# A change to a kernel

A Trainium2 kernel in raw Bass. Each change is traced through the code before it is run; then its result is given, and at the end why.

## The inputs

From the reference program:

~~~python
D_MODEL = 1024
BATCH = 1
SEQ = 1024
DEPTH = 1
DEC_BATCH = 8
DEC_SEQ = 8
PAST_LEN = 2048
PAGE_SIZE = 128
D_ATTN = D_MODEL // 2
D_CONV = D_MODEL - D_ATTN
HEAD_DIM = 64
N_HEADS = D_ATTN // HEAD_DIM
N_KV_HEADS = 2
KV_DIM = N_KV_HEADS * HEAD_DIM
WINDOW = 128
BLOCK = 128
CONV_WIDTH = 31
CONV_GROUPS = 8
MEM_LEN = 256
MEM_HEADS = 4
MEM_HEAD_DIM = D_MODEL // MEM_HEADS
N_GROUPS = 4
EXPERTS_PER_GROUP = 8
N_EXPERTS = N_GROUPS * EXPERTS_PER_GROUP
TOP_K = 2
D_EXPERT = D_MODEL // 4
D_IN = D_ATTN + 2 * KV_DIM + 2 * D_CONV
EPS = 1e-6
NEG_INF = -1e30
kernel_name = 'hymba_swa_conformer_hmoe_step'
~~~

The reference program's inputs, by name, type and shape:

~~~text
x_prompt: float32 [1, 1024, 1024]
x_sample: float32 [8, 8, 1024]
cache_swa_k: float32 [1, 8, 128, 2, 64]
cache_swa_v: float32 [1, 8, 128, 2, 64]
state_conv: float32 [1, 8, 30, 512]
cache_mem_k: float32 [1, 8, 256, 4, 256]
cache_mem_v: float32 [1, 8, 256, 4, 256]
mem_prompt: float32 [1, 256, 1024]
norm_mix_g: float32 [1, 1024]
w_in: float32 [1, 1024, 1792]
q_norm_g: float32 [1, 64]
k_norm_g: float32 [1, 64]
attn_sinks: float32 [1, 8]
conv_dw_w: float32 [1, 31, 512]
conv_dw_b: float32 [1, 512]
conv_ln_g: float32 [1, 512]
conv_ln_b: float32 [1, 512]
w_out: float32 [1, 1024, 1024]
norm_xa_g: float32 [1, 1024]
norm_mem_g: float32 [1, 1024]
w_mq: float32 [1, 1024, 1024]
w_mk: float32 [1, 1024, 1024]
w_mv: float32 [1, 1024, 1024]
mq_norm_g: float32 [1, 256]
mk_norm_g: float32 [1, 256]
w_mo: float32 [1, 1024, 1024]
norm_ffn_g: float32 [1, 1024]
w_router_group: float32 [1, 1024, 4]
b_router_group: float32 [1, 4]
w_router_expert: float32 [1, 1024, 32]
b_router_expert: float32 [1, 32]
w_exp_gate: float32 [1, 32, 1024, 256]
w_exp_up: float32 [1, 32, 1024, 256]
w_exp_down: float32 [1, 32, 256, 1024]
~~~

## The kernel

This version passes the check below. Parts that the changes do not touch are left out, as marked.

~~~python
import numpy as np
import concourse.bass as bass
from concourse import mybir
from contextlib import ExitStack
D = 1024
DC = D // 128
SEQ, DEC_B, DEC_T = 1024, 8, 8
NS = DEC_B * DEC_T
NTOK = SEQ + NS
HEADS, HD, KVH = 8, 64, 2
CONV, TAPS = 512, 31
CC = CONV // 128
# ... lines 13 to 15 left out
NG, EPG = 4, 8
NE, FE = 32, 256
NT = 9
PART = 32
NR = 24
OVER = 28
NSLOT = NR + OVER
NB = NR
EVEN = (NB + 1) // 2
POS = 256
# ... lines 26 to 36 left out
COLUMNS = [((3, 4, 0, 2), (2, 5, 0, 2)), ((2, 6, 0, 2), (3, 6, 0, 2)), ((1, 7, 0, 2), (3, 2, 0, 2)), ((3, 5, 0, 2), (0, 0, 0, 2)),
# ... lines 38 to 42 left out
BLOCKS = [0, 20, 1, 21, 22, 15, 11, 16, 2, 7, 3, 13, 14, 12, 23, 8, 4, 9, 19, 17, 18, 5, 10, 6]
FIRST = [rank_of(*b[0][0:2]) for b in COLUMNS]
SECOND = [rank_of(*b[1][0:2]) for b in COLUMNS if len(b) == 2]
FAR = [rank_of(0, 0), rank_of(0, 1)]
# ... lines 47 to 52 stand in the diff
          ("iota", POS), ("tri33", 33), ("tok", NT), ("thr", 8), ("o16", OVER)]
CAT = {}
# ... lines 55 to 72 left out
    rows = []
# ... lines 74 to 90 left out
    put("sel", np.tile(np.array(FIRST + SECOND + FAR, np.float32)[None, :], (128, 1)))
# ... lines 92 to 94 left out
def rows_of(s):
    return NS if s == 0 else 128
def weight_plan():
    need, uses = [], {}
    for n, at in enumerate(BLOCKS):
# ... lines 100 to 103 left out
    def place(w, u):
        slot[w] = u
        count[u] += 1
        landed[w] = count[u]
# ... lines 108 to 118 left out
def build(nc, i, o):
# ... lines 120 to 123 left out
    X = mybir.AxisListType.X
    ctx = ExitStack()
    with ctx:
        def sb(name, cols, dt=f32, rows=128):
# ... lines 128 to 130 left out
        W = sb("W", 38912)
        RIN, ROUT, RMQ, RMO = 0, 14336, 22528, 30720
        G = sb("G", 12800)
        cst = sb("cst", 256)
        ident, meanw = cst[:, 0:128], cst[:, 128:256]
# ... lines 136 to 140 left out
        br_bc = sb("br_bc", 36)
        dwT = sb("dwT", CC * TAPS)
        LG = sb("LG", NT * 36)
        WR = sb("WR", DC * 36)
        gate_1 = sb("gate_1", 1)
        idxs = sb("idxs", 4, i32)
        samp_i = sb("samp_i", NSLOT, i32)
        idx_i = sb("idx_i", NSLOT, i32)
# ... lines 149 to 153 left out
        def view(base, off, *dims):
            n = int(np.prod(dims))
            v = base[:, off:off + n]
            if len(dims) == 2:
                return v.rearrange("p (a b) -> p a b", a=dims[0])
            if len(dims) == 3:
                return v.rearrange("p (a b c) -> p a b c", a=dims[0], b=dims[1])
            if len(dims) == 4:
                return v.rearrange("p (a b c d) -> p a b c d", a=dims[0], b=dims[1], c=dims[2])
            return v
# ... lines 164 to 183 left out
        S = view(W, RMO, HEADS, 256)
# ... lines 185 to 214 left out
        Z3 = view(W, ROUT + 3072, D)
        H3 = view(W, ROUT + 4096, DC, 128)
# ... lines 217 to 228 left out
        def rc(name):
            lo = CAT[name][0] - CAT["tri"][0]
            return RC[:, lo:lo + CAT[name][1] - CAT[name][0]]
        tri, sel, caps, ones, iota, tri33, tok, thr, o16 = (rc(n) for n in ("tri", "sel", "caps", "ones", "iota", "tri33", "tok", "thr", "o16"))
# ... lines 233 to 239 left out
        RO, RP3, RM, RR, RQ, TABLE = tt(2, NE), tt(2, NE), tt(NE), tt(2, POS), tt(2, 2, NE), view(G, 12288, POS)
        T_EXP, T_GATE, T_FLAG, T_SAMP, T_TOK = tt(NG), tt(3), tt(NR), tt(NR), tt(NR)
        CNT, KEY, GCNT, GRANK, RANK, PERM, PSEL, OWN = tt(NE), tt(NE), tt(NG), tt(NG), tt(NE), tt(NE), tt(NSEL + 2), tt(1)
# ... lines 243 to 245 left out
        RA = view(W, ROUT + 8136, NE)
# ... lines 247 to 252 left out
        R_ROOM = view(G, 9216 - 128, 128)
        R_RANK, R_EXP, R_BASE, R_FL, R_ROW, R_GATE = (rt(2 * NT) for _ in range(6))
        RE2, RG8, RE3, R_EID = rt(2 * NT, NE), rt(2 * NT, 8), rt(OVER, NE), rt(OVER)
        R_TOK, R_FLAG, R_CAP = rt(OVER), rt(OVER), rt(NE)
# ... lines 257 to 262 stand in the diff
        WGU.append(view(W, RMQ, 2, 8192)[:, :, 6144:8192].rearrange("p g (c f) -> p g c f", c=DC))
        WGU.append(view(G, 4096, 2, DC, FE))
        WD = [view(W, a, 2, D) for _, a in SLOT] + [view(W, 12288, 2, D), view(G, 2048, 2, D)]
# ... lines 266 to 271 left out
        B = [ctx.enter_context(nc.psum_tensor(f"bank{k}", [128, 512], f32)) for k in range(8)]
# ... lines 273 to 289 left out
        M = {n: sem(n) for n in """c_in memg_in small_in bc_in win_in wout_in wmq_in wmo_in dist_in wr_in skv_in rconst_in
# ... lines 291 to 303 left out
        AFTER, ALIAS = {}, {}
        for name, (first, count) in {
# ... lines 306 to 349 left out
            "rt_done": ("ln2_done", NT),
            "lg_ready": ("ln3_done", NT),
            "h3_ready": ("ub_sig", NT),
            "r_hot": ("mk_normed", 4),
            "r_rank": ("mkt_done", 4),
            "r_rows": ("mkn_ready", 2),
# ... lines 356 to 361 stand in the diff
            "eid_ready": ("c_in", 16),
            "r_tt": ("skv_in", 80),
            "r_place": ("win_in", 64),
# ... lines 365 to 384 left out
        def bc(ap, n, axis):
            if axis == 2:
                return ap[:, :, None].to_broadcast([ap.shape[0], ap.shape[1], n])
            return ap[:, None, :].to_broadcast([ap.shape[0], n, ap.shape[1]])
# ... lines 389 to 415 left out
        def _(sp):
# ... lines 417 to 443 left out
            wr = view(WR, 0, DC, 36)
# ... lines 445 to 589 left out
        def _(pool):
# ... lines 591 to 643 left out
            def add_block(n):
                at = BLOCKS[n]
                pool.wait_ge(M["yb_readyA"], n + 1)
                pool.wait_ge(M["yb_readyD"], n + 1)
# ... lines 648 to 656 stand in the diff
                    pool.wait_ge(M["zt4_done"], 2 * n + 2)
                    at = BLOCKS[n + 2]
                    gather(idx_i[:, at:at + 1], zg_in[n % 2], ZG[n % 2])
                if n == 3:
                    pool.wait_ge(M["gate_ready"], 1)
# ... lines 662 to 669 left out
            with pool.If(total > 1):
                for n in range(NB - YBUFS, NB):
                    wait_add(pool, n)
                with pool.Fori(1, OVER + 1) as n:
                    pool.tensor_copy(idxs[:, 0:1], idx_i[:, bass.ds(n + (NR - 1), 1)])
                    pool.tensor_copy(idxs[:, 1:2], samp_i[:, bass.ds(n + (NR - 1), 1)])
                    pool.tensor_copy(gate_1[:, :], gate_s[:, bass.ds(n + (NR - 1), 1)]).then_inc(M["idx_copied"], 1)
# ... lines 677 to 688 left out
        def _(pe):
            pe.wait_ge(M["c_in"], 16)
            pe.wait_ge(M["memg_in"], 16)
            pe.transpose(B[6][:, 0:8], STAGE[0:8, :], ident[0:8, 0:8]).then_inc(M["vec_tdone"], 1)
# ... lines 693 to 719 left out
            def ln_variance(s3):
                n3 = rows_of(s3)
# ... lines 722 to 737 left out
            def ln_spread(s3):
                n3 = rows_of(s3)
# ... lines 740 to 782 left out
            for it in range(NT + 2):
# ... lines 784 to 797 left out
                if 0 <= s2 < NT:
# ... lines 799 to 819 left out
                    if s2 == 0:
                        for b in range(DEC_B):
                            rows, at = slice(32 * (b % 4), 32 * (b % 4) + 32), 256 * (b // 4)
                            for kv in range(KVH):
                                part = slice(64 * kv, 64 * kv + 64)
# ... lines 825 to 829 left out
                    else:
                        for j in range(4):
                            for kt in ([0] if s2 >= 2 else []) + [1]:
                                for kv in range(KVH):
                                    part = slice(64 * kv, 64 * kv + 64)
# ... lines 835 to 838 left out
                if 0 <= s3:
                    n3 = rows_of(s3)
# ... lines 841 to 903 left out
                if 0 <= s2 < NT:
# ... lines 905 to 912 left out
                    for k, kt in enumerate(kts):
# ... lines 914 to 917 left out
                        bank = B[2 if s2 == NT - 1 else 4] if k else B[0]
# ... lines 919 to 946 left out
                if 0 <= s2 < NT:
# ... lines 948 to 950 left out
                    if s2 == 0:
                        for part, kv in halves:
                            pe.matmul(B[6][part, 0:4 * NS], VV[0][0:n2, part], pt[0:n2, 1, kv, :], start=True, stop=False, skip_group_check=True)
                        for b in range(DEC_B):
                            cols = slice(32 * b, 32 * b + 32)
# ... lines 956 to 965 left out
            def turn_memory(b):
                pe.wait_ge(mk_in[b % 2], 16 * (b // 2 + 1))
                for mt in range(2):
                    for half, (got, done) in enumerate((("mkbA_ready", "mkb_tA"), ("mkbD_ready", "mkb_tD"))):
                        if b > 2:
                            pe.wait_ge(M[got], AFTER[got] + 2 * (b - 2) + mt - 1)
                        elif mt == 0:
                            pe.wait_ge(M["mk0_ready"], 8)
                        bank = B[(4 if mt == 0 else 0) + half]
                        for c in range(4):
                            k = 4 * half + c
                            mm = pe.transpose(bank[:, c * 128:(c + 1) * 128], MKB[b % 2][:, mt, k * 128:(k + 1) * 128], ident)
# ... lines 978 to 1013 stand in the diff
                if s1 < NT:
# ... lines 1015 to 1018 left out
                    if s1 >= 3:
                        pe.wait_ge(M["h3_ready"], AFTER["h3_ready"] + 2 * (s1 - 2))
                        pe.wait_ge(M["lg_ready"], AFTER["lg_ready"] + s1 - 2)
# ... lines 1022 to 1068 left out
                if 0 <= s2 < NT:
                    pe.wait_ge(M["p2_ready"], AFTER["p2_ready"] + s2 + 1)
                    if s1 >= 3:
                        pe.wait_ge(M["h3_ready"], AFTER["h3_ready"] + 2 * (s1 - 2))
                        pe.wait_ge(M["lg_ready"], AFTER["lg_ready"] + s1 - 2)
# ... lines 1074 to 1109 left out
                if s4 >= 0 and s3 != NT - 1:
                    route_table(s4)
                if 0 <= s3 < NT:
                    n3 = rows_of(s3)
                    pe.wait_ge(M["z3_ready"], AFTER["z3_ready"] + s3 + 1)
# ... lines 1115 to 1126 stand in the diff
                    if s2 == 0:
                        pe.wait_ge(M["wmo_in"], 64)
# ... lines 1129 to 1131 left out
                        for mm in product_pair(lambda c: OT2[:, c, 0:NS], DC, lambda c: [(B[2 + half], w_mo[:, c, 512 * half:512 * half + 512]) for half in range(2)]):
                            mm.then_inc(M["mo_done"], 1)
# ... lines 1134 to 1149 stand in the diff
            place(B[3], 0)
            pe.wait_ge(M["r_tot"], 1)
# ... lines 1152 to 1158 stand in the diff
                    for c in range(4):
                        k = 4 * half + c
                        mm = pe.transpose(B[half][:, c * 128:(c + 1) * 128], ZG[u][:, k * 128:(k + 1) * 128], ident)
                    yield mm
            def tiles_of(n):
                slots = [WSLOT[rank_of(*chunk[0:2])] for chunk in COLUMNS[BLOCKS[n]] for _ in range(chunk[3])]
# ... lines 1165 to 1180 left out
            def expert_step(n):
# ... lines 1182 to 1199 left out
                if n == 2:
                    pe.wait_ge(M["r_ov"], 1)
                    pe.matmul(B[5][:, 320:353], ROV[0:32, :], tri33[0:32, :], start=True, stop=True)
                    pe.matmul(B[5][:, 353:353 + NE], R_ROOM[0:32, :], ident[0:NE, 0:NE], start=True, stop=True).then_inc(M["r_base"], 1)
# ... lines 1204 to 1210 left out
                    pe.wait_ge(M["yb_readyA"], n)
                    pe.wait_ge(M["yb_readyD"], n)
# ... lines 1213 to 1219 stand in the diff
            weights_of(0, wgu_in, 32, [0] * SLOTS)
            gate_up(tiles_of(0), 0).then_inc(M["gu_done"], 1)
# ... lines 1222 to 1246 left out
        def _(act):
            act.wait_ge(M["vec_tdone"], 1)
            act.activation(cvec[:, 0:8], B[6][:, 0:8], ACT.Copy).then_inc(M["vec_ready"], 1)
# ... lines 1250 to 1253 left out
            for m in range(2):
# ... lines 1255 to 1259 left out
                if m == 0:
                    act.wait_ge(M["vec_tdone"], 2)
                    act.activation(cvec[:, 8:NV], B[6][:, 8:NV], ACT.Copy).then_inc(M["vec_ready"], 1)
                    act.activation(view(dwT, 0, CC, TAPS), B[6][:, 64:192].rearrange("p (c t) -> p c t", c=CC)[:, :, 0:TAPS], ACT.Copy).then_inc(M["vec_ready"], 1)
# ... lines 1264 to 1266 left out
                for half in range(2):
                    act.wait_ge(M["mv_done"], 2 * m + half + 1)
                    act.activation(MV[:, m, 512 * half:512 * half + 512], B[4 + half][:, :], ACT.Copy).then_inc(M["mv_ready"], 1)
                act.wait_ge(M["mkt_done"], 2 * m + 1)
                act.activation(MKT[:, 0:4, m * 128:(m + 1) * 128], B[6][:, :].rearrange("p (c t) -> p c t", c=4), ACT.Copy).then_inc(M["mktA_ready"], 1)
# ... lines 1272 to 1280 left out
            def build_diagonals(t0, t1):
                for t in range(t0, t1):
                    for c in range(CC):
                        at = c * TAPS + DVE_TAPS + t
                        act.activation(DIAG[:, t, c, :], ident, ACT.Copy, scale=dwT[:, at:at + 1]).then_inc(M["diag_ready"], 1)
# ... lines 1286 to 1304 left out
            for it in range(NT + 2):
# ... lines 1306 to 1343 left out
                if 0 <= s3:
                    n3 = rows_of(s3)
# ... lines 1346 to 1372 left out
                if s1 < NT:
# ... lines 1374 to 1380 left out
                    if s1 == 0:
                        for half in range(2):
                            act.wait_ge(M["skt_done"], half + 1)
                            act.activation(SKT[:, 4 * half:4 * half + 4, :], B[6 + half][:, :].rearrange("p (b t) -> p b t", b=4), ACT.Copy).then_inc(M["skt_ready"], 1)
# ... lines 1385 to 1392 left out
                if 0 <= s2 < NT:
# ... lines 1394 to 1396 left out
                    for k, kt in enumerate(kts):
# ... lines 1398 to 1401 left out
                        if s2 == 0:
                            act.activation(pt[0:nk, kt, 0, :], B[4 * k][0:nk, 0:256], ACT.Copy).then_inc(M["ptA_ready"], 1)
                        else:
                            bank = B[2 if s2 == NT - 1 else 4] if k else B[0]
                            act.activation(pt[:, kt, 0:4, :], bank[:, :].rearrange("p (h t) -> p h t", h=4), ACT.Copy).then_inc(M["ptA_ready"], 1)
                    if len(kts) == 2:
                        act.wait_ge(M["ptD_done"], seen + 2)
                        if s2 == 0:
                            act.activation(pt[0:n2, 1, 1, :], B[6][0:n2, 0:256], ACT.Copy).then_inc(M["ptA_ready"], 1)
                        else:
                            act.activation(pt[:, 1, 4:8, :], B[6][:, :].rearrange("p (h t) -> p h t", h=4), ACT.Copy).then_inc(M["ptA_ready"], 1)
# ... lines 1413 to 1433 left out
                if 0 <= s2 < NT:
                    act.wait_ge(M["pvA_done"], s2 + 1)
                    act.wait_ge(M["pvD_done"], s2 + 1)
                    if s2 >= 1:
                        act.wait_ge(M["wo_done"], 2 * s2)
                        act.activation(OT, B[6][:, :].rearrange("p (j t) -> p j t", j=4), ACT.Copy).then_inc(M["otA_ready"], 1)
                    else:
                        act.activation(OT[:, :, 0:NS].rearrange("p j (b t) -> p b j t", t=DEC_T),
                                       B[6][:, 0:4 * NS].rearrange("p (b j t) -> p b j t", b=DEC_B, j=4), ACT.Copy).then_inc(M["otA_ready"], 1)
                if it == NT + 1:
                    act.wait_ge(x1_in[1], 16)
                    act.wait_ge(M["ptD_done"], 2 * NT - 1)
# ... lines 1446 to 1452 stand in the diff
                s1, s2, s3, s4 = it, it - 1, it - 2, it - 3
                if 0 <= s4:
                    gate_exp(s4)
                if 0 <= s3 < NT:
                    n3 = rows_of(s3)
                    act.wait_ge(M["x2_ready"], AFTER["x2_ready"] + 2 * s3 + 2)
                    act.activation(SQ2[0:n3, :], XB(s3)[0:n3, :], ACT.Square, accum_out=st[0:n3, 40:41]).then_inc(M["z3_sq"], 1)
                if s2 == 0:
                    for b in range(2, DEC_B):
                        for mt in range(2):
                            act.wait_ge(M["mkb_tA"], AFTER["mkb_tA"] + 2 * b + mt + 1)
                            act.wait_ge(M["mkb_used"], b - 1)
                            act.activation(MKTB[b % 2][:, 0:4, mt * 128:(mt + 1) * 128], B[4 if mt == 0 else 0][:, :].rearrange("p (c t) -> p c t", c=4), ACT.Copy).then_inc(M["mkbA_ready"], 1)
                if 0 <= s2 < NT:
# ... lines 1467 to 1480 left out
                    if s2 == 0:
# ... lines 1482 to 1488 left out
                        act.activation(dst, src, ACT.Copy).then_inc(M["ot2A_ready"], 1)
                    else:
                        act.activation(PT2[:, 0, :, 0:n2], B[0][:, :].rearrange("p (h t) -> p h t", h=4)[:, :, 0:n2], ACT.Copy).then_inc(M["pt2A_ready"], 1)
                        act.wait_ge(M["pv2A_done"], AFTER["pv2A_done"] + s2)
                        act.wait_ge(M["mo_done"], AFTER["mo_done"] + 2 * s2)
                        act.activation(OT2[:, 0:4, 0:n2], B[6][:, :].rearrange("p (c t) -> p c t", c=4)[:, :, 0:n2], ACT.Copy).then_inc(M["ot2A_ready"], 1)
                if 1 <= s1 < NT:
                    n1 = rows_of(s1)
                    act.wait_ge(M["zt_done"], 2 * (s1 + NT + 3))
# ... lines 1498 to 1503 stand in the diff
                    if s3 >= 0:
# ... lines 1505 to 1508 left out
            def expert_step(n):
# ... lines 1510 to 1513 left out
                act.activation(AT[p], B[4 + p][:, 0:256].rearrange("p (c t) -> p c t", c=2), ACT.Copy).then_inc(M["at_ready"], 1)
# ... lines 1515 to 1517 left out
                act.activation(YB[n % YBUFS][:, 0:512], B[6][:, :], ACT.Copy).then_inc(M["yb_readyA"], 1)
# ... lines 1519 to 1522 left out
            with act.If(total > 1):
                with act.Fori(1, OVER + 1) as n:
# ... lines 1525 to 1527 left out
                    act.activation(AT[0], B[4][:, 0:256].rearrange("p (c t) -> p c t", c=2), ACT.Copy).then_inc(M["over_atr"], 1)
                    act.wait_ge(added[0], n * 32 + (ADDS0 - 32))
                    act.wait_ge(M["over_dn"], AFTER["over_dn"] + n * 2 - 1)
                    act.activation(YB[0][:, 0:512], B[6][:, :], ACT.Copy).then_inc(M["over_yA"], 1)
        @block.vector
        def _(dve):
            steps = [0]
            def link(ins):
                steps[0] += 1
                ins.then_inc(M["dve"], 1)
                dve.wait_ge(M["dve"], steps[0])
# ... lines 1539 to 1558 left out
            for m in range(2):
# ... lines 1560 to 1566 left out
                dve.tensor_reduce(st[:, 4:8], Z.rearrange("p (h d) -> p h d", h=MH), X, ALU.add).then_inc(M["mk_ssq"], 1)
# ... lines 1568 to 1604 left out
            def add_x1(s):
                n, xr = rows_of(s), XR[(s + 2) % 4]
                for half in range(2):
                    dve.wait_ge(M["wo_done"], 2 * s + half + 1)
                    cols = slice(512 * half, 512 * half + 512)
                    dve.tensor_tensor(xr[0:n, cols], B[half][held(s, half), :], xr[0:n, cols], ALU.add).then_inc(M["x1_ready"], 1)
            CUTS = [28, 40, 60, 68, 84, 116]
            for it in range(NT + 2):
# ... lines 1613 to 1663 left out
                if 0 <= s3:
                    n3 = rows_of(s3)
# ... lines 1666 to 1724 left out
                if s1 < NT:
# ... lines 1726 to 1745 left out
                    dve.tensor_tensor(kdst, kdst, bc(gk_bc[0:n1, :], KVH, 1), ALU.mult).then_inc(M["kn_ready"], 1)
                if s1 == NT:
                    dve.wait_ge(M["q2_sq"], AFTER["q2_sq"] + 2)
                    dve.tensor_reduce(st[0:NS, 32:36], Z[0:NS, :].rearrange("p (h d) -> p h d", h=MH), X, ALU.add).then_inc(M["q2_ssq"], 1)
# ... lines 1750 to 1752 left out
                    for half in range(2):
                        dve.tensor_tensor(QN2_S[0:NS, 2 * half:2 * half + 2, :], B[4 + half][held(0, half), :].rearrange("p (h d) -> p h d", h=2),
                                          bc(st[0:NS, 36 + 2 * half:38 + 2 * half], MHD, 2), ALU.mult).then_inc(M["q2n_ready"], 1)
# ... lines 1756 to 1770 left out
            def route_hot(s3):
                n = rows_of(s3)
                lg, top, key, sel = LG[0:n, 36 * s3:36 * s3 + 36], T_TOP[0:n, :], T_KEY[0:n, :], T_SEL[0:n, :]
                og = T_OG[0:n, :]
                def first_max(oh, x, best, w):
                    link(dve.tensor_reduce(best, x, X, ALU.max))
                    link(dve.scalar_tensor_tensor(key[:, 0:w], x, best, down8[0:n, 8 - w:8], ALU.is_equal, ALU.mult))
                    link(dve.tensor_reduce(top[:, 3:4], key[:, 0:w], X, ALU.max))
                    link(dve.tensor_scalar(oh, key[:, 0:w], top[:, 3:4], None, ALU.is_equal))
                if s3 == 0:
                    dve.wait_ge(M["rconst_in"], 16)
# ... lines 1782 to 1817 stand in the diff
                elif s4 == SORT_TILE:
                    a.then_inc(M["r_part"], 1)
# ... lines 1820 to 1825 stand in the diff
                near, far = bank[:, 320:320 + NSEL], bank[:, 320 + NSEL:322 + NSEL]
                second = near[:, NR:NSEL]
                link(dve.tensor_copy(dst[:, 0:NR], near[:, 0:NR]))
                lo, hi = LATE_FIRST[0], LATE_FIRST[-1] + 1
                dve.tensor_copy(dst[0:64, lo:hi], near[64:128, lo:hi])
                dve.tensor_copy(dst[0:96, FAR_FIRST:FAR_FIRST + 1], far[0:96, 0:1])
                lo, hi = HALVES[0], HALVES[-1] + 1
                link(dve.tensor_copy(dst[64:128, lo:hi], second[0:64, lo:hi]))
                for q in range(4):
                    lo, hi = QUARTER[q][0], QUARTER[q][-1] + 1
                    dve.tensor_copy(dst[96:128, lo:hi], second[32 * q:32 * q + 32, lo:hi])
                lo = QUARTER[4][0]
                return dve.tensor_copy(dst[96:128, lo:lo + 1], far[0:32, 1:2])
            def route_sort():
                link(dve.tensor_reduce(GCNT, CNT.rearrange("p (g e) -> p g e", g=NG), X, ALU.add))
                link(dve.scalar_tensor_tensor(GCNT, iota[:, 0:NG], -1.0 / 8, GCNT, ALU.mult, ALU.add))
                link(dve.scalar_tensor_tensor(KEY, iota[:, 0:NE], -1.0 / 64, CNT, ALU.mult, ALU.add))
                link(dve.tensor_tensor(GCMP, bc(GCNT, NG, 1), bc(GCNT, NG, 2), ALU.is_gt))
                link(dve.tensor_reduce(GRANK, GCMP, X, ALU.add))
                keys = KEY.rearrange("p (g e) -> p g e", g=NG)
                link(dve.tensor_tensor(ABOVE, keys[:, :, None, :].to_broadcast([128, NG, EPG, EPG]), keys[:, :, :, None].to_broadcast([128, NG, EPG, EPG]), ALU.is_gt))
# ... lines 1847 to 1856 stand in the diff
            def samples(dst, flag, src):
                link(dve.tensor_scalar(flag, src, float(SEQ), 2.0 * PAD_TOK, ALU.is_lt, ALU.mult))
                link(dve.scalar_tensor_tensor(dst, src, float(-SEQ), flag, ALU.add, ALU.add))
# ... lines 1860 to 1881 stand in the diff
                if s1 < NT:
                    n1 = rows_of(s1)
# ... lines 1884 to 1900 left out
                if 0 <= s3 < NT:
                    n3 = rows_of(s3)
# ... lines 1903 to 1906 left out
                    dve.tensor_scalar(by_row(Z3[0:n3, :], DC), XB(s3)[0:n3, :].rearrange("p (f c) -> p f c", c=DC), st[0:n3, 41:42], None, ALU.mult).then_inc(M["z3_ready"], 1)
                if 0 <= s2 < NT:
                    if s2 == 0:
# ... lines 1910 to 1914 left out
                        dve.tensor_tensor(S2S, S2S, bc(st[:, 82:84], MEM, 2), ALU.mult).then_inc(M["p2_ready"], 1)
# ... lines 1916 to 1926 left out
                    else:
# ... lines 1928 to 1935 left out
                        link(dve.reciprocal(st[0:n2, 82:86], st[0:n2, 58:62]))
                        dve.tensor_tensor(S2[0:n2, :, :], S2[0:n2, :, :], bc(st[0:n2, 82:86], MEM, 2), ALU.mult).then_inc(M["p2_ready"], 1)
                        dve.wait_ge(M["pt2D_done"], AFTER["pt2D_done"] + s2 + 1)
                        if s2 >= 2:
                            dve.wait_ge(M["pv2D_done"], AFTER["pv2D_done"] + s2 - 1)
# ... lines 1941 to 1946 stand in the diff
                if s2 >= NT:
                    route_rows(s4)
                if 0 <= s3 < NT:
                    for half in range(2):
# ... lines 1951 to 1960 stand in the diff
                        dve.wait_ge(M["q2_rs"], AFTER["q2_rs"] + s1)
                    dve.tensor_reduce(st[0:n1, 32:36], Z[0:n1, :].rearrange("p (h d) -> p h d", h=MH), X, ALU.add).then_inc(M["q2_ssq"], 1)
# ... lines 1963 to 1968 left out
                    for half in range(2):
                        dve.tensor_tensor(QN2[0:n1, 2 * half:2 * half + 2, :], B[4 + half][held(s1, half), :].rearrange("p (h d) -> p h d", h=2),
                                          bc(st[0:n1, 36 + 2 * half:38 + 2 * half], MHD, 2), ALU.mult).then_inc(M["q2n_ready"], 1)
# ... lines 1972 to 1979 stand in the diff
                    xr = XB(s2)
                    for half in range(2):
                        dve.wait_ge(M["mo_done"], AFTER["mo_done"] + 2 * s2 + half + 1)
                        cols = slice(512 * half, 512 * half + 512)
                        dve.tensor_tensor(xr[0:n2, cols], B[2 + half][held(s2, half), :], xr[0:n2, cols], ALU.add).then_inc(M["x2_ready"], 1)
                if s4 == SORT_TILE:
                    dve.wait_ge(M["r_eid"], AFTER["r_eid"] + 1)
                    dve.tensor_scalar(rid_i[0:1, :], B[1][0:1, 64:64 + NE], PAD_TOK, None, ALU.add).then_inc(M["eid_ready"], 1)
# ... lines 1988 to 1994 left out
            def route_bases():
                dve.wait_ge(M["r_base"], 1)
                link(dve.tensor_copy(RBASE, B[5][:, 320:353]))
                dve.tensor_copy(R_CAP, B[5][:, 353:353 + NE]).then_inc(M["r_taken"], 1)
# ... lines 1999 to 2114 left out
~~~

## The check

Each version is built for the chip and then run in the instruction-level simulator with its race detector on. The run must end, and the outputs must be finite and agree with the reference within bounds. A version can fail by a data race, a semaphore race, a deadlock, NaN or inf, wrong values, a read of memory that it has not written, or a refusal by the build. The simulator fills memory that was never written with NaN and refuses most reads of bytes that still belong to an earlier tile.

## Change 1, to the kernel above

~~~diff
--- before.py
+++ after.py
@@ -47,6 +47,7 @@
 LATE_FIRST = [k for k, b in enumerate(COLUMNS) if b[0][2] == 2]
 FAR_FIRST = [b[0] for b in COLUMNS].index((0, 0, 4, 3))
 HALVES = [k for k, b in enumerate(COLUMNS) if len(b) == 2 and b[1][3] == 2]
+assert BLOCKS[0] == 0 and [c[2:4] for c in COLUMNS[0]] == [(0, 2), (0, 2)]
 QUARTER = [[k for k, b in enumerate(COLUMNS) if len(b) == 2 and b[1][2:4] == (q, 1)] for q in range(5)]
 NSEL = len(FIRST) + len(SECOND)
 CONSTS = [("ident", 128), ("mean", 128), ("dist", 256), ("dist_s", 772), ("tri", 128), ("sel", NSEL + 2), ("caps", NE), ("ones", 128),
@@ -257,6 +258,7 @@
         RE4 = RE3.rearrange("p k e -> p (k e)")[:, 0:2 * NT * NE].rearrange("p (t e) -> p t e", e=NE)
         assert _r[0] <= 2048
         RRO, RQO = view(G, 9216, 2 * NT, 128), view(G, 11520, 2 * NT, 2, OVER)
+        LT, PAIR = view(G, 12544, 128), view(G, 12672, 36)
         gate_s = dwT[:, 0:NSLOT]
         SLOT = [(0, 4096), (6144, 10240), (RMQ, RMQ + 4096), (RMO, RMO + 4096)]
         WGU = [view(W, a, 2, DC, FE) for a, _ in SLOT]
@@ -356,6 +358,9 @@
             "r_acc": ("mktD_ready", 2),
             "r_table": ("vec_tdone", 2),
             "r_exp": ("sst_ready", 2),
+            "lt_ready": ("kT_ready", NT),
+            "rtt_done": ("kT_done", NT),
+            "r_odds": ("kn_ready", NT),
             "r_part": ("memg_in", 16),
             "r_perm": ("bc_in", 80),
             "r_eid": ("dist_in", 16),
@@ -648,9 +653,9 @@
                 if n >= 2:
                     wait_add(pool, n - 2)
                 add_rows(idx_i[:, at:at + 1], samp_i[:, at:at + 1], YB[n % YBUFS], added[n % YBUFS])
-            pool.wait_ge(M["route_ready"], 1)
             pool.wait_ge(M["z3_out"], 16 * NT)
             for n in range(2):
+                pool.wait_ge(M["route_ready"], n + 1)
                 gather(idx_i[:, BLOCKS[n]:BLOCKS[n] + 1], zg_in[n], ZG[n])
             for n in range(NB + 3):
                 if n + 2 < NB:
@@ -978,36 +983,53 @@
                         mm.then_inc(M[done], 1)
             def route_rank(s4):
                 n4 = rows_of(s4)
+                if s4:
+                    pe.wait_ge(M["r_acc"], AFTER["r_acc"] + s4)
+                    pe.matmul(B[3][:, 0:NE], ones, RA, start=True, stop=False)
                 pe.wait_ge(M["r_hot"], AFTER["r_hot"] + s4 + 1)
-                mm = pe.matmul(B[3][0:n4, 0:NE], tri[0:n4, 0:n4], RM[0:n4, :], start=True, stop=(s4 == 0))
-                if s4:
-                    mm = pe.matmul(B[3][:, 0:NE], ones, RA, start=False, stop=True)
-                mm.then_inc(M["r_rank"], 1)
+                pe.matmul(B[3][0:n4, 0:NE], tri[0:n4, 0:n4], RM[0:n4, :], start=(s4 == 0), stop=True).then_inc(M["r_rank"], 1)
+            def table_part(bank, c, n4):
+                for k in range(2):
+                    lo = 64 * c + NE * k
+                    mm = pe.matmul(bank[lo:lo + NE, 64:64 + POS], RQ[0:n4, k, c, :], RR[0:n4, k, :], start=True, stop=True, skip_group_check=True)
+                return mm
             def route_table(s4):
                 n4 = rows_of(s4)
                 pe.wait_ge(M["r_rows"], AFTER["r_rows"] + s4 + 1)
                 if s4 < NT - 1:
                     pe.wait_ge(M["r_gates"], s4 + 1)
-                cols = 2 if s4 < NT - 1 else 1
                 if s4 == SORT_TILE:
                     pe.wait_ge(M["r_part"], AFTER["r_part"] + 1)
                     pe.matmul(B[3][:, 320:320 + NE], ones, RA, start=True, stop=True)
-                for k in range(2):
-                    mm = pe.matmul(B[3][0:cols * NE, 64:64 + POS], RQ[0:n4, k, 0:cols, :].rearrange("p c e -> p (c e)"), RR[0:n4, k, :], start=(k == 0), stop=(k == 1))
+                mm = table_part(B[3], 0, n4)
+                if s4 < NT - 1:
+                    mm = table_part(B[3], 1, n4)
                 mm.then_inc(M["r_table"], 1)
+            def router(s3):
+                n3 = rows_of(s3)
+                wr = view(WR, 0, DC, 36)
+                pe.wait_ge(M["wr_in"], 32)
+                for c in range(DC):
+                    if c % 4 == 0:
+                        pe.wait_ge(M["h3_ready"], AFTER["h3_ready"] + 2 * s3 + c // 4 + 1)
+                    lo = 64 * (c % 2)
+                    mm = pe.matmul(B[1][lo:lo + 36, 0:n3], wr[:, c, :], H3[:, c, 0:n3], start=(c < 2), stop=(c >= DC - 2), skip_group_check=True)
+                mm.then_inc(M["rt_done"], 1)
+            def router_turn(s3):
+                n3 = rows_of(s3)
+                pe.wait_ge(M["lt_ready"], AFTER["lt_ready"] + s3 + 1)
+                pe.matmul(B[1][0:n3, 256:292], LT[0:100, 0:n3], PAIR[0:100, :], start=True, stop=True).then_inc(M["rtt_done"], 1)
             def expert_numbers():
                 pe.wait_ge(M["r_perm"], AFTER["r_perm"] + 1)
                 pe.wait_ge(M["lg_ready"], AFTER["lg_ready"] + SORT_TILE + 2)
                 pe.matmul(B[1][0:1, 64:64 + NE], tok[0:NE, 1:2], PERM[0:NE, :], start=True, stop=True).then_inc(M["r_eid"], 1)
             def place(bank, lo):
-                rows = slice(lo, lo + NE)
+                rows = slice(lo, lo + 2 * NE)
                 pe.matmul(bank[:, 320:320 + NSEL], TABLE[rows, 0:128], PSEL[rows, 0:NSEL], start=True, stop=True)
                 pe.matmul(bank[:, 320 + NSEL:322 + NSEL], TABLE[rows, 128:POS], PSEL[rows, NSEL:NSEL + 2], start=True, stop=True).then_inc(M["r_place"], 1)
             def last_gates():
                 pe.wait_ge(M["r_gates"], NT)
-                for k in range(2):
-                    mm = pe.matmul(B[6][NE:2 * NE, 0:POS], RQ[:, k, 1, :], RR[:, k, :], start=(k == 0), stop=(k == 1))
-                mm.then_inc(M["r_gtable"], 1)
+                table_part(B[6], 1, 128).then_inc(M["r_gtable"], 1)
             pe.wait_ge(M["x1_ready"], 2 * NT)
             for it in range(1, NT + 3):
                 s1, s2, s3, s4 = it, it - 1, it - 2, it - 3
@@ -1115,12 +1137,12 @@
                     for half in range(2):
                         for c in range(4):
                             k = 4 * half + c
-                            mm = pe.transpose(B[half][:, c * 128:c * 128 + n3], Z3[0:n3, k * 128:(k + 1) * 128], ident[0:n3, 0:n3])
+                            mm = pe.transpose(B[1 - half][:, c * 128:c * 128 + n3], Z3[0:n3, k * 128:(k + 1) * 128], ident[0:n3, 0:n3])
                         mm.then_inc(M["z3t_done"], 1)
-                    if s3 == NT - 1:
-                        route_table(s4)
-                def output_half(half):
+                def output_half(half, turned=-1):
                     for c in range(DC):
+                        if c == 3 and turned >= 0:
+                            router_turn(turned)
                         mm = pe.matmul(B[2 + half][0:n2, :], OT2[:, c, 0:n2], w_mo[:, c, 512 * half:512 * half + 512], start=(c == 0), stop=(c == DC - 1))
                     mm.then_inc(M["mo_done"], 1)
                 if 0 <= s2 < NT:
@@ -1134,16 +1156,16 @@
                     else:
                         output_half(0)
                 if 0 <= s3 < NT:
-                    pe.wait_ge(M["h3_ready"], AFTER["h3_ready"] + 2 * s3 + 2)
-                    pe.wait_ge(M["wr_in"], 32)
-                    wr = view(WR, 0, DC, 36)
-                    for c in range(DC):
-                        mm = pe.matmul(B[1][0:n3, 0:36], H3[:, c, 0:n3], wr[:, c, :], start=(c == 0), stop=(c == DC - 1))
-                    mm.then_inc(M["rt_done"], 1)
+                    router(s3)
                 if 0 < s2 < NT:
                     if s4 >= 0:
                         pe.wait_ge(M["r_acc"], AFTER["r_acc"] + s4 + 1)
-                    output_half(1)
+                    output_half(1, s3)
+                elif s3 == NT - 1:
+                    route_table(s4)
+                    router_turn(s3)
+                elif s3 == 0:
+                    router_turn(s3)
                 if s4 == SORT_TILE:
                     expert_numbers()
             pe.wait_ge(M["r_tt"], AFTER["r_tt"] + 1)
@@ -1152,7 +1174,7 @@
             pe.matmul(B[5][0:32, 256:257], RA, ones[:, 0:1], start=True, stop=True).then_inc(M["r_cnt"], 1)
             last_gates()
             pe.wait_ge(M["r_tt"], AFTER["r_tt"] + 2)
-            place(B[6], NE)
+            place(B[6], 2 * NE)
             def turn_rows(n, u, rows_in, count, banks=(0, 1)):
                 pe.wait_ge(rows_in, count)
                 for half in range(2):
@@ -1213,7 +1235,7 @@
                 weights_of(n, wdn_in, 16, WDN_AFTER)
                 for mm in down(tiles_of(n), p):
                     mm.then_inc(M["dn_done"], 1)
-            pe.wait_ge(M["route_ready"], 1)
+            pe.wait_ge(M["route_ready"], 2)
             for mm in turn_rows(0, 0, zg_in[0], 16):
                 mm.then_inc(M["zt4_done"], 1)
             pe.wait_ge(M["hg_ready"], 2)
@@ -1446,7 +1468,7 @@
                     sum_sq(NT + 3, rows_of(1), XB(1))
             def gate_exp(s4):
                 lg = LG[0:rows_of(s4), 36 * s4:36 * s4 + 36]
-                act.wait_ge(M["r_hot"], AFTER["r_hot"] + s4 + 1)
+                act.wait_ge(M["r_odds"], AFTER["r_odds"] + s4 + 1)
                 act.activation(T_EXP[0:rows_of(s4), :], lg[:, 0:NG], ACT.Exp, accum_out=T_GATE[0:rows_of(s4), 0:1])
                 act.activation(T_GATE[0:rows_of(s4), 1:2], lg[:, 4:5], ACT.Exp).then_inc(M["r_exp"], 1)
             for it in range(NT + 3):
@@ -1498,6 +1520,11 @@
                     for half in range(2):
                         act.wait_ge(M["mq_done"], AFTER["mq_done"] + 2 * s1 + half + 1)
                         act.activation(Z[0:n1, 512 * half:512 * half + 512], B[4 + half][held(s1, half), :], ACT.Square).then_inc(M["q2_sq"], 1)
+                if 0 <= s3 < NT:
+                    n3 = rows_of(s3)
+                    act.wait_ge(M["rt_done"], AFTER["rt_done"] + s3 + 1)
+                    act.activation(LT[0:36, 0:n3], B[1][0:36, 0:n3], ACT.Copy)
+                    act.activation(LT[64:100, 0:n3], B[1][64:100, 0:n3], ACT.Copy).then_inc(M["lt_ready"], 1)
                 if 2 <= s1 + 1 < NT:
                     nxt = s1 + 1
                     act.wait_ge(x1_in[nxt % 4], 16 * (nxt // 4 + 1))
@@ -1782,36 +1809,34 @@
                     link(dve.memset(RA, 0.0))
                     link(dve.memset(TABLE[0:NE, :], PAD_TOK))
                     link(dve.memset(TABLE[NE:2 * NE, :], 0.0))
+                    link(dve.memset(TABLE[2 * NE:4 * NE, :], 0.0))
                     link(dve.tensor_scalar(down8, iota[:, 0:8], -1.0, 8.0, ALU.mult, ALU.add))
                 dve.wait_ge(M["lg_ready"], AFTER["lg_ready"] + s3 + 1)
                 first_max(og, lg[:, 0:NG], top[:, 0:1], NG)
-                link(dve.tensor_scalar(lg[:, 0:NG], lg[:, 0:NG], top[:, 0:1], None, ALU.subtract))
-                link(dve.tensor_scalar(sel, lg[:, NG:NG + EPG], og[:, 0:1], None, ALU.mult))
-                for g in range(1, NG):
-                    link(dve.scalar_tensor_tensor(sel, lg[:, NG + EPG * g:NG + EPG * g + EPG], og[:, g:g + 1], sel, ALU.mult, ALU.add))
+                own = RP3[0:n, 0, :]
+                link(dve.tensor_tensor(own.rearrange("p (g e) -> p g e", g=NG), lg[:, NG:36].rearrange("p (g e) -> p g e", g=NG), bc(og, EPG, 2), ALU.mult))
+                link(dve.tensor_reduce(sel, own.rearrange("p (g e) -> p e g", g=NG), X, ALU.add))
                 first_max(T_O[0:n, 0, :], sel, top[:, 1:2], EPG)
                 link(dve.scalar_tensor_tensor(sel, T_O[0:n, 0, :], -3e38, sel, ALU.mult, ALU.add))
                 first_max(T_O[0:n, 1, :], sel, top[:, 2:3], EPG)
                 for k in range(2):
                     link(dve.tensor_tensor(RO[0:n, k, :].rearrange("p (g e) -> p g e", g=NG), bc(og, EPG, 2), bc(T_O[0:n, k, :], NG, 1), ALU.mult))
-                link(dve.tensor_tensor(lg[:, 4:5], top[:, 2:3], top[:, 1:2], ALU.subtract))
                 dve.tensor_tensor(RM[0:n, :], RO[0:n, 0, :], RO[0:n, 1, :], ALU.add).then_inc(M["r_hot"], 1)
+                link(dve.tensor_scalar(lg[:, 0:NG], lg[:, 0:NG], top[:, 0:1], None, ALU.subtract))
+                dve.tensor_tensor(lg[:, 4:5], top[:, 2:3], top[:, 1:2], ALU.subtract).then_inc(M["r_odds"], 1)
             def route_rows(s4):
                 n = rows_of(s4)
-                keep, gate = LG[0:n, 36 * s4 + 5:36 * s4 + 9], LG[0:n, 36 * s4 + 9:36 * s4 + 11]
-                part = T_GATE[0:n, :]
+                keep = LG[0:n, 36 * s4 + 5:36 * s4 + 9]
                 link(dve.tensor_scalar(RQ[0:n, :, 0, :], RO[0:n], tok[0:n, s4:s4 + 1], None, ALU.mult))
                 dve.wait_ge(M["r_rank"], AFTER["r_rank"] + s4 + 1)
                 link(dve.tensor_tensor(RP3[0:n], RO[0:n], bc(B[3][0:n, 0:NE], 2, 1), ALU.mult))
                 link(dve.tensor_reduce(keep[:, 0:2], RP3[0:n], X, ALU.add))
                 link(dve.tensor_scalar(RR[0:n, 0, :], iota[0:n, :], keep[:, 0:1], None, ALU.is_equal))
                 dve.tensor_scalar(RR[0:n, 1, :], iota[0:n, :], keep[:, 1:2], None, ALU.is_equal).then_inc(M["r_rows"], 1)
-                dve.wait_ge(M["r_exp"], AFTER["r_exp"] + s4 + 1)
-                link(dve.tensor_scalar(part[:, 2:3], part[:, 1:2], 1.0, part[:, 0:1], ALU.add, ALU.mult))
-                link(dve.reciprocal(gate[:, 0:1], part[:, 2:3]))
-                link(dve.tensor_tensor(gate[:, 1:2], gate[:, 0:1], part[:, 1:2], ALU.mult))
-                link(dve.tensor_scalar(RQ[0:n, 0, 1, :], RO[0:n, 0, :], gate[:, 0:1], None, ALU.mult))
-                dve.tensor_scalar(RQ[0:n, 1, 1, :], RO[0:n, 1, :], gate[:, 1:2], None, ALU.mult).then_inc(M["r_gates"], 1)
+            def route_shares(s4):
+                n = rows_of(s4)
+                keep, gate = LG[0:n, 36 * s4 + 5:36 * s4 + 9], LG[0:n, 36 * s4 + 9:36 * s4 + 11]
+                part = T_GATE[0:n, :]
                 a = dve.tensor_tensor(RA[0:n, :], RA[0:n, :], RM[0:n, :], ALU.add)
                 if s4 == NT - 1:
                     a.then_inc(M["r_tot"], 1)
@@ -1820,6 +1845,12 @@
                     dve.wait_ge(M["r_part"], AFTER["r_part"] + 1)
                 else:
                     link(a)
+                dve.wait_ge(M["r_exp"], AFTER["r_exp"] + s4 + 1)
+                link(dve.tensor_scalar(part[:, 2:3], part[:, 1:2], 1.0, part[:, 0:1], ALU.add, ALU.mult))
+                link(dve.reciprocal(gate[:, 0:1], part[:, 2:3]))
+                link(dve.tensor_tensor(gate[:, 1:2], gate[:, 0:1], part[:, 1:2], ALU.mult))
+                link(dve.tensor_scalar(RQ[0:n, 0, 1, :], RO[0:n, 0, :], gate[:, 0:1], None, ALU.mult))
+                dve.tensor_scalar(RQ[0:n, 1, 1, :], RO[0:n, 1, :], gate[:, 1:2], None, ALU.mult).then_inc(M["r_gates"], 1)
                 link(dve.tensor_tensor(RP3[0:n], RO[0:n], bc(iota[0:n, 0:NE], 2, 1), ALU.mult))
                 link(dve.tensor_reduce(keep[:, 2:4], RP3[0:n], X, ALU.add))
             def place_blocks(dst, bank):
@@ -1847,10 +1878,11 @@
                 ranks = RANK.rearrange("p (g e) -> p g e", g=NG)
                 link(dve.tensor_reduce(ranks, ABOVE, X, ALU.add))
                 link(dve.scalar_tensor_tensor(ranks, bc(GRANK, EPG, 2), float(EPG), ranks, ALU.mult, ALU.add))
-                link(dve.tensor_tensor(RP3[0:64], ident[0:64, 0:64].rearrange("p (k e) -> p k e", k=2), bc(RANK[0:64, :], 2, 1), ALU.mult))
-                link(dve.tensor_reduce(OWN[0:64, :], RP3[0:64].rearrange("p k e -> p (k e)"), X, ALU.add))
+                own4 = RR[:, 1, 0:128]
+                link(dve.tensor_tensor(own4.rearrange("p (k e) -> p k e", k=4), ident.rearrange("p (k e) -> p k e", k=4), bc(RANK, 4, 1), ALU.mult))
+                link(dve.tensor_reduce(OWN, own4, X, ALU.add))
                 dve.tensor_scalar(PERM[0:NE, :], iota[0:NE, 0:NE], OWN[0:NE, :], None, ALU.is_equal).then_inc(M["r_perm"], 1)
-                link(dve.tensor_scalar(PSEL[0:64, :], sel[0:64, :], OWN[0:64, :], None, ALU.is_equal))
+                link(dve.tensor_scalar(PSEL, sel, OWN, None, ALU.is_equal))
                 dve.wait_ge(M["r_perm"], AFTER["r_perm"] + 1)
                 link(dve.tensor_tensor(KEY[0:NE, :], PERM[0:NE, :], caps[0:NE, :], ALU.mult))
                 link(dve.tensor_reduce(cap_e[0:NE, :], KEY[0:NE, :], X, ALU.add))
@@ -1860,22 +1892,27 @@
             def route_add(s4):
                 dve.wait_ge(M["r_table"], AFTER["r_table"] + s4 + 1)
                 if s4 < NT - 1:
-                    link(dve.tensor_tensor(TABLE[0:2 * NE, :], TABLE[0:2 * NE, :], B[3][0:2 * NE, 64:64 + POS], ALU.add))
+                    link(dve.tensor_tensor(TABLE, TABLE, B[3][:, 64:64 + POS], ALU.add))
                 if s4 == SORT_TILE:
                     link(dve.tensor_copy(CNT, B[3][:, 320:320 + NE]))
                 if s4 == NT - 1:
-                    dve.tensor_tensor(TABLE[0:NE, :], TABLE[0:NE, :], B[3][0:NE, 64:64 + POS], ALU.add).then_inc(M["r_tt"], 1)
+                    dve.tensor_tensor(TABLE[0:2 * NE, :], TABLE[0:2 * NE, :], B[3][0:2 * NE, 64:64 + POS], ALU.add).then_inc(M["r_tt"], 1)
                     dve.wait_ge(M["r_place"], AFTER["r_place"] + 1)
+                    dve.tensor_copy(idx_i[0:64, 0:1], B[3][0:64, 320:321])
+                    dve.tensor_copy(idx_i[64:128, 0:1], B[3][0:64, 320 + NR:321 + NR]).then_inc(M["route_ready"], 1)
                     link(place_blocks(T_TOK, B[3]))
-                    dve.tensor_copy(idx_i[:, 0:NR], T_TOK).then_inc(M["route_ready"], 1)
-                    dve.wait_ge(M["r_gtable"], 1)
-                    dve.tensor_tensor(TABLE[NE:2 * NE, :], TABLE[NE:2 * NE, :], B[6][NE:2 * NE, 0:POS], ALU.add).then_inc(M["r_tt"], 1)
-                    samples(T_SAMP, T_FLAG, T_TOK)
-                    dve.tensor_copy(samp_i[:, 0:NR], T_SAMP)
-                    dve.wait_ge(M["r_place"], AFTER["r_place"] + 2)
-                    place_blocks(gate_s, B[6]).then_inc(M["gate_ready"], 1)
+                    dve.tensor_copy(idx_i[:, 1:NR], T_TOK[:, 1:NR]).then_inc(M["route_ready"], 1)
                 else:
                     dve.sem_inc(M["r_acc"], 1)
+            def last_gates():
+                dve.wait_ge(M["r_gtable"], 1)
+                dve.tensor_tensor(TABLE[2 * NE:4 * NE, :], TABLE[2 * NE:4 * NE, :], B[6][2 * NE:4 * NE, 64:64 + POS], ALU.add).then_inc(M["r_tt"], 1)
+                samples(T_SAMP, T_FLAG, T_TOK)
+                dve.tensor_copy(samp_i[:, 0:NR], T_SAMP)
+                dve.wait_ge(M["r_place"], AFTER["r_place"] + 2)
+                place_blocks(gate_s, B[6]).then_inc(M["gate_ready"], 1)
+            dve.memset(LT, 0.0)
+            dve.tensor_tensor(PAIR, ident[:, 0:36], ident[:, 64:100], ALU.add)
             norm_z(NT + 3, rows_of(1), XB(1))
             for it in range(1, NT + 3):
                 s1, s2, s3, s4 = it, it - 1, it - 2, it - 3
@@ -1941,6 +1978,7 @@
                         dve.tensor_copy(PT2[:, 1, :, 0:n2], B[1][:, :].rearrange("p (h t) -> p h t", h=4)[:, :, 0:n2]).then_inc(M["pt2D_ready"], 1)
                         if s4 >= 0:
                             route_rows(s4)
+                            route_shares(s4)
                         dve.wait_ge(M["pv2D_done"], AFTER["pv2D_done"] + s2)
                         dve.wait_ge(M["mo_done"], AFTER["mo_done"] + 2 * s2)
                         dve.tensor_copy(OT2[:, 4:8, 0:n2], B[7][:, :].rearrange("p (c t) -> p c t", c=4)[:, :, 0:n2]).then_inc(M["ot2D_ready"], 1)
@@ -1951,10 +1989,15 @@
                         dve.wait_ge(M["z3t_done"], AFTER["z3t_done"] + 2 * s3 + half + 1)
                         if s3:
                             dve.wait_ge(M["rt_done"], AFTER["rt_done"] + s3)
-                        src = B[half][:, :].rearrange("p (c t) -> p c t", c=4)[:, :, 0:n3]
+                        src = B[1 - half][:, :].rearrange("p (c t) -> p c t", c=4)[:, :, 0:n3]
                         dve.tensor_tensor(H3[:, 4 * half:4 * half + 4, 0:n3], src, gain(V_FFN + 4 * half, 4, n3), ALU.mult).then_inc(M["h3_ready"], 1)
+                if s2 >= NT and s4 < NT - 1:
+                    route_shares(s4)
                 if s4 >= 0:
                     route_add(s4)
+                if s4 == NT - 1:
+                    route_shares(s4)
+                    last_gates()
                 if s1 < NT:
                     dve.wait_ge(M["q2_sq"], AFTER["q2_sq"] + 2 * s1 + 2)
                     if s1:
@@ -1972,8 +2015,8 @@
                 if s4 == SORT_TILE:
                     route_sort()
                 if 0 <= s3 < NT:
-                    dve.wait_ge(M["rt_done"], AFTER["rt_done"] + s3 + 1)
-                    dve.tensor_tensor(LG[0:n3, 36 * s3:36 * s3 + 36], B[1][0:n3, 0:36], br_bc[0:n3, :], ALU.add).then_inc(M["lg_ready"], 1)
+                    dve.wait_ge(M["rtt_done"], AFTER["rtt_done"] + s3 + 1)
+                    dve.tensor_tensor(LG[0:n3, 36 * s3:36 * s3 + 36], B[1][0:n3, 256:292], br_bc[0:n3, :], ALU.add).then_inc(M["lg_ready"], 1)
                 if 0 <= s3 < NT:
                     route_hot(s3)
                 if 0 <= s2 < NT:
~~~

### Trace

1. Hunks in order.
- Assert on BLOCKS[0] and COLUMNS[0].
- New views LT = G[12544:12672], PAIR = G[12672:12708].
- New semaphore aliases lt_ready, rtt_done, r_odds.
- Pool: route_ready waited per gather, values 1 and 2.
- PE route_rank: ones·RA first, then tri·RM, into B[3][:, 0:32].
- PE table_part: two 32-row quadrants per call, of B[3] or B[6], columns 64:320.
- PE router into B[1][0:36] and [64:100]; router_turn into B[1][:, 256:292]; place uses 64 rows.
- PE z3 transposes go to B[1 - half]; route_table(s4) for s3 == NT-1 moves after router.
- place(B[6], 64); PE waits route_ready 2.
- ACT: gate_exp waits r_odds; two copies B[1] to LT, increment lt_ready.
- DVE: route_hot reworked through RP3, route_rows split from route_shares, own4 in RR, TABLE on 128 rows, last_gates, memset LT, PAIR, LG read from B[1][:, 256:292].

2. Assert and space. BLOCKS[0] is 0. COLUMNS[0] is ((3,4,0,2),(2,5,0,2)), so c[2:4] is (0,2) twice and the assert holds. TABLE is `view(G, 12288, POS)`, ending at 12544, where LT starts. PAIR ends at 12708, below 12800. RQO ends at 11520 + 18·2·28 = 12528, over TABLE and short of LT.

3. Who used G[12544:12708] before the new writes? `dve.memset(LT, 0.0)` and the PAIR add stand on DVE just before `norm_z(NT + 3, ...)`, with no wait of their own. The views of G for the attention phase are left out, so an earlier reader on another engine cannot be named.

4. Are the memset of LT and the write of PAIR ordered before their users? Neither line carries then_inc or link.
- PAIR is read by `router_turn`, behind lt_ready, behind rt_done, behind `h3_ready`, which a later DVE instruction increments.
- ACT writes LT[0:36] and LT[64:100] behind rt_done, the same chain.
- The Trainium skill, "PSUM — Partial Sum Buffer", states that the VectorE and ScalarE queues are strict FIFO and that an increment attached to an engine instruction fires on its completion. The h3_ready increment comes many DVE instructions later, on trip it = 2, with link waits between.
- The first ACT copy into LT has no increment; lt_ready sits on the second, on the same FIFO queue, and the two write disjoint partitions.
Rows 36:64 of LT hold 0 from the memset, so the 100-row contraction reads written bytes. PAIR[p, j] is 1 for p = j or p = 64 + j, which adds the two halves.

5. Router accumulation. c = 0 starts at partition 0 with 36 rows, quadrants 0 and 1; c = 1 starts at partition 64, quadrants 2 and 3. The zero regions are disjoint, so both `start` flags stand. Could router overwrite B[1] while DVE still reads it? Half 0 of the transposes now lies in B[1]; `c % 4 == 0` at c = 0 waits h3_ready 2·s3 + 1, the DVE read of B[1]. At c = 4 it waits 2·s3 + 2 for H3[4:8], read from B[0]. For s3 = 0: 1 and 2; s3 = 8: 17 and 18. router_turn writes B[1] after lt_ready s3 + 1, when both ACT reads are done.

6. B[1] at the next trip. DVE reads B[1][:, 256:292] after rtt_done s3 + 1. The next PE writer: for s1 ≥ 3, PE waits `lg_ready + s1 - 2`, which is s3' with s3' = s1 - 2, the count after the previous tile; it stands in the s1 block and in the s2 block. At it = 11, s1 = 11 and s2 = 10, neither block runs, but s3 = 9 has no transposes. At it = 10, s2 = 9, neither block runs, and s3 = 8 transposes. Who orders them after LG of tile 7? `z3_ready + 9` comes from DVE at it = 10, after the lg_ready instruction at it = 9 and the links of route_hot(7). The first transposes now hit B[1] rather than B[0]; both follow the same wait. PT2 reads of B[1] by DVE precede z3t through pt2D_ready, whose PE waits are left out. `expert_numbers` waits lg_ready SORT_TILE + 2 = s3 + 1, after the LG read.

7. LT reuse: ACT copy for s3 + 1 follows rt_done s3 + 2, later on PE than router_turn(s3); the Trainium skill, "TensorE: Matmul & The Clock Gate", states matmuls end in program order. Closed by rt_done.

8. route_rank. s4 = 1 waits r_acc 1, issued by `dve.sem_inc` after route_add(0) and its linked B[3] read; route_shares(0), with the linked RA add, precedes route_add(0) in trip it = 3. At it = 10 (s4 = 7), route_shares(7) precedes route_add(7), so r_acc reaches 8 for route_rank(8). RA is next written in route_shares(s4), after route_rows(s4) waited r_rank s4 + 1. For s4 ≥ 1, n4 = 128: start over all quadrants, then accumulate. s4 = 0: single start on 64 rows.

9. B[3] at it = 10. route_table(7) now follows router(8) and waits r_rows 8 and r_gates 8. DVE order: route_rows(7), H3 halves, route_shares(7), route_add(7), LG(8). PE order: transposes, router(8), route_table(7), router_turn(8). r_gates 8 needs r_exp 8: ACT gate_exp(7) opens trip 10, behind r_odds 8 from route_hot(7) at it = 9. DVE H3 needs z3t_done and rt_done 8, which PE gives before. ACT's LT copy follows rt_done 9. No cycle. At it = 2, s2 = 1, so `output_half(1, 0)` turns tile 0; the `elif s3 == 0` branch is dead. At it = 1, turned = -1 skips the turn. Nine turns in all.

10. Deadlock in the middle trips? At c == 3 PE waits lt_ready; ACT reaches the LT copy after OT2 and the mq_done waits of s1, all given earlier on PE. DVE waits rtt_done after route_add and the q2 work; PE's r_acc s4 + 1 wait precedes output_half(1) and route_add precedes the LG wait. The ACT lines 1467 to 1488 are left out.

11. The table. Quadrant lo = 0, 32 hold tokens for k = 0, 1; 64, 96 hold gates. Each matmul starts its own quadrant; RQ[0:n4, k, c, :] is [n4, 32]. TABLE rows 0:32 start at PAD_TOK, the rest at 0. place contracts 64 rows with PSEL, and OWN[p] = RANK[p mod 32] on all 128 partitions, so the two k halves sum. `place(B[6], 64)` takes both operands from partition 64. It writes columns 320 upward after r_tt 2, the DVE read of B[6][64:128, 64:320]. own4 overwrites RR[:, 1, 0:128] in route_sort, after route_add(SORT_TILE) waited r_table; the next route_rows rewrites it in full.

12. route_hot. `own` sits in RP3[:, 0, :], linked on write and read. The subtraction on lg[0:4] moves after first_max; top[0:1] is not rewritten. lg[4:5] is written after the linked read of lg[4:36]. gate_exp waits r_odds, and the subtraction is linked before it. T_GATE reuse: route_shares(s4 - 1) precedes route_hot(s4) on DVE, with links after its reads.

13. Early index. idx_i[0:64, 0] from near[0:64, 0], idx_i[64:128, 0] from second[0:64, 0], matching block 0 as two halves. The increment sits on the second copy. Pool gathers column 0 at 1 and column 20 at 2. A value of 1 can only come from the first increment. The later copy writes columns 1:24, disjoint from the gather's read. At s4 = 8, route_shares gives r_tot and r_gates 9 before last_gates waits r_gtable, and PE's place(B[3], 0) needs only r_tt 1.

14. Weighing. No fault is certain on the printed lines. The riskiest new access is the unlinked write of LT and PAIR, read by router_turn behind `lt_ready`, itself behind `h3_ready`; next come the swapped banks of the z3 transposes, whose guards are partly left out, and prior users of G[12544:]. The forecast is a pass, with a data race as the likeliest alternative.

Verdict before the run: it passes the check (chance of passing: 62 in 100).

### Result

The version passed the check.

## Why change 1 passed

A near version failed with a data race:

~~~text
PsumBankConflict: PSUM bank conflict (core 0): PE WRITE(bank1) and the earlier PE WRITE(bank1) both use PSUM bank 1, partitions 0-31, and nothing orders them: the earlier instruction is PE instruction #1572 and engine PE is only synchronized with PE instructions through #1568. PSUM collision: two Tensor Engine matmuls from different row tiles (stationary operands at SBUF partitions 0 and 64, tiling mode 64x64) write the same PSUM bank quadrant (partitions 0-63 and 0-63) without ordering. The PE array runs different row tiles of one tiling mode concurrently; on trn2 this is NRT error 1004 (PSUM_COLLISION) at 4 or more fp32 columns per matmul and silently wrong sums at 1-2 columns.
[cut]
~~~

From that version to this one (the hunks that bear on the fault; 4 others are left out):

~~~diff
--- before.py
+++ after.py
@@ -259,5 +259,5 @@
         assert _r[0] <= 2048
         RRO, RQO = view(G, 9216, 2 * NT, 128), view(G, 11520, 2 * NT, 2, OVER)
-        LT = view(G, 12544, 128)
+        LT, PAIR = view(G, 12544, 128), view(G, 12672, 36)
         gate_s = dwT[:, 0:NSLOT]
         SLOT = [(0, 4096), (6144, 10240), (RMQ, RMQ + 4096), (RMO, RMO + 4096)]
@@ -1019,6 +1019,5 @@
                 n3 = rows_of(s3)
                 pe.wait_ge(M["lt_ready"], AFTER["lt_ready"] + s3 + 1)
-                pe.matmul(B[1][0:n3, 256:292], LT[0:36, 0:n3], ident[0:36, 0:36], start=True, stop=False)
-                pe.matmul(B[1][0:n3, 256:292], LT[64:100, 0:n3], ident[64:100, 64:100], start=False, stop=True).then_inc(M["rtt_done"], 1)
+                pe.matmul(B[1][0:n3, 256:292], LT[0:100, 0:n3], PAIR[0:100, :], start=True, stop=True).then_inc(M["rtt_done"], 1)
             def expert_numbers():
                 pe.wait_ge(M["r_perm"], AFTER["r_perm"] + 1)
@@ -1912,4 +1912,6 @@
                 dve.wait_ge(M["r_place"], AFTER["r_place"] + 2)
                 place_blocks(gate_s, B[6]).then_inc(M["gate_ready"], 1)
+            dve.memset(LT, 0.0)
+            dve.tensor_tensor(PAIR, ident[:, 0:36], ident[:, 64:100], ALU.add)
             norm_z(NT + 3, rows_of(1), XB(1))
             for it in range(1, NT + 3):
~~~

The weakest place was `router_turn`, which has to add the two halves of the router product held in `LT[0:36]` and `LT[64:100]`. The change does it in one instruction: `pe.matmul(B[1][0:n3, 256:292], LT[0:100, 0:n3], PAIR[0:100, :], start=True, stop=True)`. Both operands start at partition 0, so only one row tile writes the bank. `dve.memset(LT, 0.0)` makes rows 36:64 written and zero. `PAIR`, the sum of `ident[:, 0:36]` and `ident[:, 64:100]`, has a 1 at rows j and 64 + j.

The near version issued two matmuls, with stationary operands `LT[0:36, 0:n3]` and `LT[64:100, 0:n3]`, both into `B[1][0:n3, 256:292]` with no wait between them. The message names bank 1, stationary partitions 0 and 64, and output partitions 0-63 twice. That fits n3 = 64 for tile 0; the pair is likely these two.

The rule comes from the message and agrees with the Trainium skill, "PSUM — Partial Sum Buffer": different row tiles of one tiling mode may not write one bank quadrant together; program order does not separate them, and at 4 or more columns (36 here) error 1004 is raised. The two writes per `place` share a row tile, `router` and `table_part` use column tiles, and `place(B[6], 2 * NE)` waits on `r_tt`. The chip was not run.

The trace in hindsight. The forecast was right. The trace never named the row-tile rule: step 4 checked the 100-row contraction only for written bytes and values, and step 14 ranked the unlinked writes of `LT` and `PAIR` as riskiest. Steps 4 and 5 came closest to the deciding line. One sentence of step 9 is false: at it = 1, s2 is 0, so `if 0 < s2 < NT` is not entered and `output_half(1, s3)` is not called; no `turned = -1` skips a turn there, though the count of nine turns stands. Steps 3, 6 and 10 rested on left-out lines: earlier users of `G[12544:12708]`, the PE waits on `pt2D_ready`, and part of the ACT trip. The pass settles those doubts for the simulator, including the swapped `B[1 - half]` banks.

To carry over. When a change adds accumulating matmuls into one PSUM bank, compare the start partitions of their stationary operands. Two different row tiles of one tiling mode writing the same bank quadrant need a wait or an explicit drain between them; here one matmul from one start partition takes the place of the pair.
